# A change to a kernel

A Trainium2 kernel in raw Bass. Each change is traced through the code before it is run; then its result is given, and at the end why.

## The inputs

From the reference program:

~~~python
D_MODEL = 1024
BATCH = 1
SEQ = 256
DEPTH = 1
GRID_W = 64
CTX_LEN = 256
RMS_EPS = 1e-6
N_MOD = 6
NA_HEADS = 8
NA_HEAD_DIM = 64
NA_WIDTH = NA_HEADS * NA_HEAD_DIM
WIN_ROWS = 8
WIN_COLS = 16
NA_QCB = 16
NA_KCB = 32
HG_HEADS = 4
HG_DK = 128
HG_DV = 128
HG_KEY_WIDTH = HG_HEADS * HG_DK
HG_WIDTH = HG_HEADS * HG_DV
HG_CHUNK = 64
GQA_Q_HEADS = 8
GQA_KV_HEADS = 2
GQA_HEAD_DIM = 64
GQA_Q_WIDTH = GQA_Q_HEADS * GQA_HEAD_DIM
GQA_KV_WIDTH = GQA_KV_HEADS * GQA_HEAD_DIM
GQA_BLOCK = 128
ROPE_THETA = 10000.0
N_BRANCHES = 3
BRANCH_W = 512
N_GROUPS = 4
EXPERTS_PER_GROUP = 4
N_EXPERTS = N_GROUPS * EXPERTS_PER_GROUP
TOP_K = 2
EXPERT_HIDDEN = 512
IN_SPLITS = (NA_WIDTH, NA_WIDTH, NA_WIDTH,
             HG_KEY_WIDTH, HG_KEY_WIDTH, HG_KEY_WIDTH, HG_WIDTH, HG_WIDTH,
             GQA_Q_WIDTH, GQA_KV_WIDTH, GQA_KV_WIDTH,
             D_MODEL, D_MODEL, D_MODEL)
kernel_name = 'hybrid_na_hgrn2_gqa_hmoe_dit'
_drawn_inputs = setup_inputs
def setup_inputs(seed: int = 0) -> dict:
    key = jax.random.key(seed)
    ks = iter(jax.random.split(key, 32))
    d = D_MODEL
    def nrm(shape, s):
        return jax.random.normal(next(ks), shape, jnp.float32) * s
    return {
        'x': nrm((BATCH, SEQ, d), 1.0),
        'c': nrm((BATCH, d), 1.0),
        'ctx': nrm((BATCH, CTX_LEN, d), 1.0),
        'c_ctx': nrm((d,), 1.0),
        'w_ada': nrm((DEPTH, d, N_MOD * d), 0.5 * d ** -0.5),
        'b_ada': nrm((DEPTH, N_MOD * d), 0.02),
        'g_mix': 1.0 + nrm((DEPTH, d), 0.1),
        'g_ffn': 1.0 + nrm((DEPTH, d), 0.1),
        'w_in': nrm((DEPTH, d, IN_COLS), d ** -0.5),
        'na_rpb': nrm((DEPTH, NA_HEADS, 2 * WIN_ROWS - 1, 2 * WIN_COLS - 1), 0.1),
        'hg_lb_logits': nrm((DEPTH, 2, HG_KEY_WIDTH), 1.0),
        'hg_norm_g': 1.0 + nrm((DEPTH, HG_DV), 0.1),
        'gqa_qnorm_g': 1.0 + nrm((DEPTH, GQA_HEAD_DIM), 0.1),
        'gqa_knorm_g': 1.0 + nrm((DEPTH, GQA_HEAD_DIM), 0.1),
        'w_branch': nrm((DEPTH, N_BRANCHES, BRANCH_W, d), BRANCH_W ** -0.5),
        'w_out': nrm((DEPTH, d, d), d ** -0.5),
        'w_group_router': nrm((DEPTH, d, N_GROUPS), d ** -0.5),
        'b_group_router': nrm((DEPTH, N_GROUPS), 0.01),
        'w_expert_router': nrm((DEPTH, d, N_EXPERTS), d ** -0.5),
        'b_expert_router': nrm((DEPTH, N_EXPERTS), 0.01),
        'w_exp_gate': nrm((DEPTH, N_EXPERTS, d, EXPERT_HIDDEN), d ** -0.5),
        'w_exp_up': nrm((DEPTH, N_EXPERTS, d, EXPERT_HIDDEN), d ** -0.5),
        'w_exp_down': nrm((DEPTH, N_EXPERTS, EXPERT_HIDDEN, d), EXPERT_HIDDEN ** -0.5),
        'g_final': 1.0 + nrm((d,), 0.1),
    }
def setup_inputs(seed=0):
    import zlib
    import numpy as np
    out = dict(_drawn_inputs(seed))
    spreads = {}
    factors = {'b_ada': 3.642,
     'g_mix': 2.972,
     'na_rpb': 8.0,
     'hg_norm_g': 4.031,
     'gqa_qnorm_g': 8.0,
     'gqa_knorm_g': 8.0,
     'b_group_router': 53.874,
     'b_expert_router': 64.0,
     'g_ffn': 4.481}
    for name, (base, spread) in spreads.items():
        noise = np.random.default_rng([zlib.crc32(name.encode()), seed]).standard_normal(out[name].shape)
        drawn = base * np.exp(spread * noise) if base else spread * noise
        out[name] = jnp.asarray(drawn.astype(out[name].dtype))
    for name, factor in factors.items():
        out[name] = (out[name] * factor).astype(out[name].dtype)
    return out
~~~

## The kernel

This version passes the check below. Parts that the changes do not touch are left out, as marked.

~~~python
import numpy as np
import concourse.bass as bass
from concourse import mybir
from concourse.alu_op_type import AluOpType as ALU
from contextlib import ExitStack
F32 = mybir.dt.float32
I32 = mybir.dt.int32
I8 = mybir.dt.int8
U32 = mybir.dt.uint32
ACT = mybir.ActivationFunctionType
AX = mybir.AxisListType
P = 128
D = 1024
KD = D // P
L = 256
# ... lines 16 to 19 left out
HD = 64
NH = 8
HGH = 4
# ... lines 23 to 37 left out
FRONT = ["ff", "fb", "hq", "hg", "hi", "nk", "nq", "nv", "gq", "gkv"]
FRONT += [f"gate{i}" for i in range(6)]
FRONT += ["br0", "br1", "br2", "out0", "out1"]
FSLOTS = 3
SLOTS = 10
SLOT = 4096
RING_SLOTS = (3, 4, 5, 6, 7, 0, 9, 8, 1, 2)
LAP = 2 * len(RING_SLOTS) + 3
# ... lines 46 to 49 left out
SLOT_OF = [n % FSLOTS for n in range(len(FRONT))]
USES = [len([n for n in range(1, len(FRONT)) if SLOT_OF[n] == s]) for s in range(FSLOTS)]
MIXES = 4
# ... lines 53 to 60 stand in the diff
    else:
        n = 2
    return [(name, i, "dve" if name[:2] in ("br", "ou") else "act") for i in range(n)]
FILLS = [f for g in FRONT if g[:3] != "out" for f in group_fills(g)]
# ... lines 65 to 84 stand in the diff
FILLER_AT = {i: [] for i in range(STEPS)}
for _i, _n in enumerate(FILLER):
    FILLER_AT[_i * STEPS // len(FILLER)].append(_n)
G_STEP = [i for i in range(STEPS) if fill_no("gkv", 1) in FILLER_AT[i]][0]
GATE_FILLS = fill_no("gate5", 1)
LEVELS = 8
# ... lines 91 to 101 left out
def shared_no(name, i=0):
    return SHARED.index((name, i))
def build(nc, d):
    ctx = ExitStack()
    with ctx:
        TOTAL = 56470
# ... lines 108 to 113 stand in the diff
        route_bank = (banks[7], banks[6])
        def at(start, *dims):
            n = int(np.prod(dims))
            v = sb[:, start:start + n]
            if len(dims) == 2:
                v = v.rearrange("p (a b) -> p a b", b=dims[1])
            if len(dims) == 3:
                v = v.rearrange("p (a b c) -> p a b c", b=dims[1], c=dims[2])
            return v
        slot = [at(i * SLOT, SLOT) for i in range(9)]
        A0 = FSLOTS * SLOT
        na_k = at(A0, 4, 2 * L)
# ... lines 126 to 131 stand in the diff
        probs = at(A0 + 9216, 2, 512)
        probsT = at(A0 + 8192, 2, 512)
        ada_mix = [at(o, KD, 512) for o in (A0, A0 + SLOT, A0 + 2 * SLOT)]
        gkv = at(A0 + 11264, 4, 256)
        B0 = A0 + 3 * SLOT
        hT = at(B0, KD, 2 * L)
        F0 = B0 + 4096
        T_lat = at(F0, 8, L)
        forget = at(F0, 2, 8, L)
# ... lines 141 to 146 stand in the diff
        o_sb, o_tmp = at(F0, 4, L), at(F0 + 1024, 4, L)
        b_rows = at(F0, 2, 512)
        C0 = F0 + 8192
# ... lines 150 to 152 left out
        v_hg = at(C0 + 2048, 4, 512)
        x_nat = at(C0 + 2048, NT, D)
        ada_rows = at(C0 + 2048, 2, 512)
        AT = at(C0 + 4096, 4, 512)
# ... lines 157 to 159 left out
        g_sq = at(C0 + 4096, 1536)
# ... lines 161 to 170 left out
        na_q = at(C0 + 9216, 4, L)
# ... lines 172 to 177 stand in the diff
        S_now = [at(C0 + 12288 + 256 * i, NT, P) for i in range(2)]
# ... lines 179 to 190 left out
        def sm(name):
            o, dims = SM[name]
            return small[:, o:o + int(np.prod(dims))] if len(dims) == 1 else at(E0 + o, *dims)
# ... lines 194 to 205 left out
        lb_e, lb_p = keep(8), keep(8)
        warm = keep(1)
        g_ms = keep(24)
        nmax = keep(32)
        sums = keep(32)
# ... lines 211 to 231 left out
        ada_part = [spare[:, i, :] for i in range(2)]
# ... lines 233 to 248 left out
        def sem(name):
            return ctx.enter_context(nc.semaphore(name))
        x_in = [sem(f"x_in{i}") for i in range(4)]
        mix_in, ff_in = [sem(f"mix_in{i}") for i in range(MIXES)], [sem(f"ff_in{i}") for i in range(4)]
        first_in = sem("first_small_in")
        mix_ready, mix_out = sem("mix_ready"), sem("mix_out")
# ... lines 255 to 257 left out
        w_in_ = [sem(f"weights_in{i}") for i in range(FSLOTS)]
        place_in = [sem(f"place_in{i}") for i in range(LAP)]
# ... lines 260 to 276 stand in the diff
        sig_gates = sem("sig_gates")
# ... lines 278 to 302 left out
        part_sum, fin_bias_ready, fin_root, fin_rec = [sem(n) for n in ("part_sum", "fin_bias_ready", "fin_root", "fin_rec")]
# ... lines 304 to 314 stand in the diff
            first, n = u % LAP, 512 * len(b)
            if first < 2 * len(RING_SLOTS):
                start = 2048 * (first % 2) + 512 * b[0]
                return slot[RING_SLOTS[first // 2]][:, start:start + n]
# ... lines 319 to 332 left out
        def _(sp):
# ... lines 334 to 356 left out
            for g in range(MIXES):
                sp.dma_start(ada_mix[g].rearrange("p a b -> p (a b)"), d["ada_mix"][g, :, :]).then_inc(mix_in[g], 16)
                cols = slice(1024 * g, 1024 * g + 1024)
                sp.dma_start(slot[0][:, cols], d["front_w"][0, :, cols]).then_inc(ff_in[g], 16)
# ... lines 361 to 363 left out
            for n, name in enumerate(FRONT):
                if name == "ff":
                    continue
                if earlier(n):
                    sp.wait_ge(fill_ready, multiplied(FRONT[earlier(n)[-1]]))
# ... lines 369 to 376 left out
                if name == "out0":
                    load_both(3)
                    sp.wait_ge(routes_ready, 1)
                    sp.wait_ge(gqa_ready, 1)
# ... lines 381 to 385 left out
                s = SLOT_OF[n]
                sp.dma_start(slot[s][:, 0:cols], d["front_w"][n, :, 0:cols]).then_inc(w_in_[s], 16)
                if name == "hq":
                    sp.wait_ge(ones_set, 1)
# ... lines 390 to 402 stand in the diff
                    sp.dma_start(row5.rearrange("p (a b) -> p a b", a=2), d["b_rows"][:, 2:4, :]).then_inc(row5_in, 16)
                    sp.dma_start(x_nat, d["x_nat"]).then_inc(xnat_in, 16)
            sp.wait_ge(out_by["dve"], 4)
            load_unit(9)
            sp.wait_ge(fill_ready, multiplied("br2"))
            load_both(5)
            load_both(6)
            sp.wait_ge(out_by["dve"], 12)
            load_both(7)
            sp.wait_ge(fill_ready, multiplied("out0"))
# ... lines 413 to 444 left out
        def _(pool):
            steps = [0]
            def link(ins):
                steps[0] += 1
                ins.then_inc(p_step, 1)
                pool.wait_ge(p_step, steps[0])
            pool.wait_ge(small_in, 16)
            for c_, s_, g in ((qcos, qsin, "gqn"), (kcos, ksin, "gkn")):
                gn = sm(g).unsqueeze(1).broadcast_to([P, NT, HD])
                gs = sm(g + "_swapped").unsqueeze(1).broadcast_to([P, NT, HD])
# ... lines 455 to 462 stand in the diff
                    pool.wait_ge(xy_ready, LEVELS + 2)
                if q == 4 * PARTS:
                    pool.wait_ge(shared_out, shared_no("kc", 3) + 1)
                w = ada_part[q % 2].rearrange("p (k c) -> p k c", k=PART_K)
# ... lines 467 to 472 left out
                ins.then_inc(ada_part_used, 1)
                pool.wait_ge(ada_part_used, q + 1)
                if q % PARTS == PARTS - 1:
                    pool.sem_inc(ada_summed, 1)
            pool.wait_ge(g_tab, 1)
            pool.wait_ge(g_rec, 1)
# ... lines 479 to 519 left out
        def _(act):
            act.dma_start(cvec, d["cvec"]).then_inc(c_in, 16)
            act.dma_start(small[:, 0:SMALL_FIRST], d["small_w"][:, 0:SMALL_FIRST]).then_inc(first_in, 16)
            for k in range(0, KD, 2):
                act.wait_ge(x_in[k // 2], 16)
                act.activation(sq[:, k, :], hT[:, k, :], ACT.Square).then_inc(sq_by["act"], 1)
# ... lines 526 to 531 left out
            act.activation(rstd_row, pv_bank[:, :], ACT.Sqrt, bias=sm("eps"), scale=1.0 / D).then_inc(rms_root, 1)
            for g in range(MIXES):
                act.wait_ge(mix_ready, g + 1)
# ... lines 535 to 542 stand in the diff
                ps = banks[BANK_OF[n]]
                act.wait_ge(fill_ready, n + 1)
                two = ps[:, :].rearrange("p (a b) -> p a b", a=2)
                done = out_by["act"]
                if name in ("ff", "fb"):
                    act.activation(forget[:, :, 4 * (name == "fb") + i, :], two, ACT.Sigmoid).then_inc(done, 1)
                elif name in ("hq", "hg"):
# ... lines 550 to 565 stand in the diff
                    act.activation(gkv[:, 2 * i:2 * i + 2, :], two, ACT.Copy).then_inc(done, 1)
                elif name[:4] == "gate":
                    c = 4 * int(name[4:]) + 2 * i
                    if c == 0:
                        act.wait_ge(shared_out, shared_no("s0", 1) + 1)
                    act.activation(gates[:, c:c + 2, :], two, ACT.Copy).then_inc(done, 1)
            def level_keys(v):
                m = 1 << (v - 1)
# ... lines 574 to 591 stand in the diff
                               shared[shared_no("osq", i) % 2][:, :].rearrange("p (a b) -> p a b", a=2),
                               ACT.Sqrt, bias=sm("eps"), scale=1.0 / P).then_inc(shared_out, 1)
            for i in range(STEPS):
                for e in range(2):
# ... lines 596 to 598 left out
                    act.activation(probs[:, e, :], score[e][:, :], ACT.Exp, bias=nmax[:, 2 * i + e:2 * i + e + 1],
                                   accum_out=sums[:, 2 * i + e:2 * i + e + 1]).then_inc(exp_ready, 1)
# ... lines 601 to 608 stand in the diff
                               ACT.Sigmoid).then_inc(sig_gates, 1)
            act.activation(stat[:, 4:5], sm("eps"), ACT.Sqrt)
            for t in range(NT):
                for i in range(2):
# ... lines 613 to 622 left out
                    if i == 0:
                        act.activation(x1_bias[:, t:t + 1], x1_part[:, u:u + 1], ACT.Identity, bias=sm("eps"),
                                       scale=1.0 / D).then_inc(x1_bias_ready, 1)
                act.wait_ge(x1_bias_ready, t + 1)
                act.activation(stat[:, t:t + 1], x1_part[:, u:u + 1], ACT.Sqrt, bias=x1_bias[:, t:t + 1],
                               scale=1.0 / D).then_inc(x1_root, 1)
            act.wait_ge(x1_rec, NT)
            act.wait_ge(xT_ready, 2 * NT + 1)
            act.activation(x_nat[:, 1, :], x_nat[:, 1, :], ACT.Copy, scale=x1_inv[:, 1:2]).then_inc(xn_ready, 1)
            act.wait_ge(gexp_in, 1)
            act.activation(r_eg, r_eg, ACT.Exp).then_inc(gexp_out, 1)
            act.wait_ge(gexp_in, 2)
            act.activation(r_d, r_d, ACT.Exp).then_inc(gexp_out, 1)
            def pair(n):
                act.wait_ge(gate_ready, n + 1)
                act.wait_ge(he_ready, n)
                act.activation(sl, banks[2][:, :], ACT.Silu).then_inc(silu_ready, 1)
# ... lines 640 to 662 left out
            for t in range(NT):
# ... lines 664 to 667 left out
                act.activation(stat[:, 2 + t:3 + t], fin_part[:, NT + t:NT + t + 1], ACT.Sqrt, bias=fin_bias[:, t:t + 1],
                               scale=1.0 / D).then_inc(fin_root, 1)
# ... lines 670 to 677 left out
        def _(pe):
            def take_slot(n):
                pe.wait_ge(w_in_[SLOT_OF[n]], 16 * len([m for m in earlier(n) + [n] if m]))
            def lhs(w, k, c, width=512):
                return w[:, k * width + c:k * width + c + P]
            def fill(n, ks=range(KD)):
                name, i, _ = FILLS[n]
                ps = banks[BANK_OF[n]]
# ... lines 686 to 696 stand in the diff
                    for c in range(2):
# ... lines 698 to 704 stand in the diff
                elif name == "gkv":
                    for c in range(2):
                        for k in range(KD):
                            t = 2 * i + c
                            ins = pe.matmul(ps[:, c * 256:(c + 1) * 256], hT[:, k, t * P:(t + 1) * P],
                                            w[:, k * 256:(k + 1) * 256], start=(k == 0), stop=(k == KD - 1))
                elif name[:2] == "br":
                    b = int(name[2])
                    src = (aT, bT, cT)[b]
                    for c in range(2):
                        for k in range(4):
                            ins = pe.matmul(ps[:, c * L:(c + 1) * L], lhs(w, k, (2 * i + c) * P, D), src[:, k, :],
                                            start=(k == 0), stop=(k == 3))
                elif name[:3] == "out":
                    for k in ks:
                        if name == "out0" and i == 0 and k % 2 == 0:
                            pe.wait_ge(out_by["dve"], 8 + k // 2 + 1)
                        ins = pe.matmul(ps[:, :], yT[:, k, i * P:(i + 1) * P], w[:, k * 512:(k + 1) * 512],
                                        start=(k == 0), stop=(k == KD - 1))
# ... lines 724 to 729 stand in the diff
                return shared[n % 2]
            def level(v):
                pe.wait_ge(xy_ready, v + 1)
                pe.wait_ge(k_level_ready, v)
                for t in range(NT):
                    ps = take_shared(shared_no(f"lev{v}", t))
                    for h in range(HGH):
                        o = h * L + t * P
                        if v == 0:
                            kk, qq = k_both[:, h, t * P:(t + 1) * P], QR[:, h, t * P:(t + 1) * P]
                        else:
                            kk = k_level[:, h, t * P:(t + 1) * P]
                            qq = two_halves(A0 + 7168 + HALF + o, HALF, 1 << (v - 1), P)
                        ins = pe.matmul(ps[:, h * P:(h + 1) * P], kk, qq, start=True, stop=True)
                    ins.then_inc(shared_ready, 1)
            def across():
                pe.wait_ge(xy_ready, LEVELS + 1)
# ... lines 747 to 753 left out
            def ctx_keys(parts):
                pe.wait_ge(kc_ready, 1)
                for q in parts:
# ... lines 757 to 759 left out
                        ins = pe.transpose(ps[:, h * P:(h + 1) * P], Kc[:, dr * 4 + h, t * P:(t + 1) * P], ident)
# ... lines 761 to 767 stand in the diff
                        for t in range(NT):
                            ins = pe.matmul(ps[:, h * P:(h + 1) * P], kc_tile(dr, t, h), v_hg[:, NT + t, h * P:(h + 1) * P],
# ... lines 770 to 774 left out
            def outputs():
                pe.wait_ge(xy_ready, LEVELS + 2)
# ... lines 777 to 796 left out
            def turn_gqa_queries():
                pe.wait_ge(gqa_ready, 1)
                for i in range(2):
                    ps = take_shared(shared_no("gqT", i))
                    for r in range(2):
                        for t in range(NT):
                            src = gq[:, t, (2 * i + r) * P:(2 * i + r + 1) * P]
# ... lines 804 to 810 left out
            def ada_turn(g):
                pe.wait_ge(ada_summed, POOLED.index(g) + 1)
                ps = take_shared(shared_no("ada", g))
                src = ada_place(g)
# ... lines 815 to 829 left out
            def turn_probs(i):
                for e in range(2):
# ... lines 832 to 834 left out
                        ins = pe.transpose(ps[:, c * P:(c + 1) * P], probs[:, e, c * P:(c + 1) * P], ident)
# ... lines 836 to 841 stand in the diff
                for j in range(4):
                    for e in range(2):
                        v = na_v[:, j, (2 * c + e) * HD:(2 * c + e + 1) * HD] if kind == "na" else \
                            gkv[:, j, P + e * HD:P + (e + 1) * HD]
# ... lines 846 to 848 left out
            def mix(g):
                pe.wait_ge(mix_in[g], 16)
                if g > 1:
                    pe.wait_ge(mix_out, g - 1)
# ... lines 853 to 857 left out
            def mix_turn(g):
                pe.wait_ge(mix_out, g + 1)
# ... lines 860 to 879 left out
            for k in range(KD):
                g = k // MIX_K
                pe.wait_ge(h_ready, k + 1)
                if k % 2 == 0:
                    pe.wait_ge(ff_in[k // 2], 16)
                for i in range(4):
# ... lines 886 to 893 left out
                    if k == KD - 1:
                        ins.then_inc(fill_ready, 1)
            pe.wait_ge(small_in, 16)
            for n in range(4, fill_no("hg", 1)):
                fill(n)
# ... lines 899 to 920 stand in the diff
                scores(i)
# ... lines 922 to 1152 left out
        def _(dve):
            steps = [0]
            def link(ins):
                steps[0] += 1
                ins.then_inc(v_step, 1)
                dve.wait_ge(v_step, steps[0])
# ... lines 1159 to 1168 left out
            def add_ada(g):
                n = shared_no("ada", g)
                ps = shared_wait(n)
                if g in ROW_GROUPS:
# ... lines 1173 to 1175 left out
                    dst = row2[:, 512 * r:512 * r + 512]
                    dve.tensor_tensor(dst, ps[:, :], b_rows[:, r, :], ALU.add).then_inc(shared_out, 1)
                else:
                    parts, dst = ps[:, :].rearrange("p (c q) -> p c q", c=4), mod[:, 4 * g:4 * g + 4, 0]
                    dve.tensor_reduce(dst, parts, AX.X, ALU.add).then_inc(shared_out, 1)
            b_ada = sm("b_ada")
            dve.wait_ge(first_in, 16)
            for g in range(MIXES):
# ... lines 1184 to 1189 left out
                dve.sem_inc(shared_out, 1)
                both = mod[:, 0:2 * KD, :].rearrange("p (a b) s -> p a b s", a=2)[:, :, ks, :]
                bias = b_ada[:, 0:2 * KD].rearrange("p (a b) -> p a b", a=2)[:, :, ks].unsqueeze(3).broadcast_to([P, 2, MIX_K, 2])
# ... lines 1193 to 1196 left out
                for k in range(KD)[ks]:
                    for s in range(2):
                        ins = dve.tensor_scalar(hT[:, k, s * L:(s + 1) * L], hT[:, k, s * L:(s + 1) * L],
                                                A_mix[:, k, s:s + 1], mod[:, k, s:s + 1], ALU.mult, ALU.add)
# ... lines 1201 to 1208 stand in the diff
            link(dve.tensor_scalar(span, lower, -1.0, 1.0, ALU.mult, ALU.add))
            for dr in range(2):
                name = ("ff", "fb")[dr]
                for h in range(HGH):
                    j = dr * 4 + h
                    dve.wait_ge(out_by["act"], emptied(fill_no(name, h))[1])
# ... lines 1215 to 1221 left out
                for h in range(HGH):
                    j = dr * 4 + h
                    dst = kcn[:, j, :]
# ... lines 1225 to 1234 left out
            dve.sem_inc(kc_ready, 1)
            dve.tensor_tensor(k_both, Y[:, 0:4, :], X[:, 4:8, :], ALU.add)
            dve.wait_ge(out_by["act"], emptied(fill_no("hq", 1))[1])
            dve.tensor_tensor(QR, QR, sig_q, ALU.mult).then_inc(silu_hg, 1)
            dve.wait_ge(silu_hg, 1)
# ... lines 1240 to 1247 left out
            dve.tensor_tensor(bT, bT, sig_g, ALU.mult).then_inc(silu_hg, 1)
            def products(v):
                for t in range(NT):
                    n = shared_no(f"lev{v}", t)
                    ps = shared_wait(n)[:, :].rearrange("p (h t) -> p h t", h=HGH)
                    dst = AT[:, t, :].rearrange("p (h t) -> p h t", h=HGH)
                    if v == 0:
                        m = ident.unsqueeze(1).broadcast_to([P, HGH, P])
                        dve.tensor_tensor(dst, ps, m, ALU.mult).then_inc(shared_out, 1)
                    else:
                        m = masks[:, v - 1, :].unsqueeze(1).broadcast_to([P, HGH, P])
                        dve.wait_ge(shared_out, n - 1)
                        dve.copy_predicated(dst, m, ps).then_inc(shared_out, 1)
            def join(v):
# ... lines 1262 to 1267 left out
                left = pairs[:, :, 0:1].broadcast_to([P, nb, m])
                right = pairs[:, :, 1:2].broadcast_to([P, nb, m])
                dve.tensor_tensor(xv[:, :, 1, :], xv[:, :, 1, :], left, ALU.mult)
                ins = dve.tensor_tensor(yv[:, :, 0, :], yv[:, :, 0, :], right, ALU.mult)
                if v < LEVELS:
                    ins.then_inc(xy_ready, 1)
                    dve.tensor_tensor(T_of[v], pairs[:, :, 0], pairs[:, :, 1], ALU.mult).then_inc(v_step, 1)
# ... lines 1275 to 1278 left out
            T_of = [at(F0, 2048)]
            for v in range(1, LEVELS):
# ... lines 1281 to 1286 stand in the diff
                products(v)
# ... lines 1288 to 1293 stand in the diff
                shared_copy(shared_no("lev8", dr), AT[:, NT + dr, :])
            dve.wait_ge(v_step, steps[0])
            dve.wait_ge(xy_ready, LEVELS + 1)
# ... lines 1297 to 1302 stand in the diff
                dve.reciprocal(half, half).then_inc(o_rec, 1)
# ... lines 1304 to 1312 left out
            def gqa_squares():
                wait_emptied(dve, fill_no("gkv", 1))
                q = gq.rearrange("p t n -> p (t n)")
# ... lines 1316 to 1324 stand in the diff
                kind, t, c = UNITS[i]
                if i == 0:
                    dve.wait_ge(bias_in, 16)
                for e in range(2):
# ... lines 1329 to 1335 left out
                    dve.tensor_reduce(nmax[:, u:u + 1], s[:, :], AX.X, ALU.max, negate=True).then_inc(max_ready, 1)
# ... lines 1337 to 1342 left out
            def values_out(k):
                dve.wait_ge(pv_ready, 4 * (k + 1))
                dst = (aT if k < 2 else cT)[:, :, (k % 2) * P:(k % 2 + 1) * P]
                dve.tensor_copy(dst, pv_bank[:, :].rearrange("p (c q) -> p c q", c=4)).then_inc(pv_out, 1)
# ... lines 1347 to 1652 left out
def level_masks():
    i = np.arange(P)
    out = np.zeros((P, LEVELS - 1, P), np.int8)
    for v in range(LEVELS - 1):
        m = 1 << v
        same = (i[:, None] // (2 * m)) == (i[None, :] // (2 * m))
        right = (i // m) % 2 == 1
# ... lines 1660 to 1751 left out
~~~

## The check

Each version is built for the chip and then run in the instruction-level simulator with its race detector on. The run must end, and the outputs must be finite and agree with the reference within bounds. A version can fail by a data race, a semaphore race, a deadlock, NaN or inf, wrong values, a read of memory that it has not written, or a refusal by the build. The simulator fills memory that was never written with NaN and refuses most reads of bytes that still belong to an earlier tile. The race detector takes semaphore waits and drains, with what follows from them, as order. Queue order serves between TensorE's matmuls and transposes, except in the row-tile case below; on another engine it does not order a compute instruction's write after an earlier compute instruction's read, whatever the distance. It also counts as data races, when nothing orders them, two engines on one PSUM bank and 32-partition quadrant, reads included; two matmuls from different row tiles of one tiling mode into one bank and quadrant; and two Pool instructions in which different Q7 cores both read or both write the same 16 partitions, the cores being counted from each operand's start partition. A wait on an engine's compute instruction covers its earlier compute instructions. Most reads of SBUF or PSUM bytes last written under another tensor's name are refused, padding included.

## Change 1, to the kernel above

~~~diff
--- before.py
+++ after.py
@@ -53,8 +53,18 @@
 MIX_K = KD // MIXES
 def earlier(n):
     return [m for m in range(n) if SLOT_OF[m] == SLOT_OF[n]]
+SEVEN = ("hi", "nk", "nv")
+PRODUCTS = 7
+def product_no(name, last):
+    return PRODUCTS * SEVEN.index(name) + last
+def sums_no(name, last):
+    return 7 * SEVEN.index(name) + last
+def operand_no(name, last):
+    return 1 + 4 * SEVEN.index(name) + last
 def group_fills(name):
-    if name in ("ff", "fb", "hi", "nk", "nv"):
+    if name in SEVEN:
+        return [(name, 0, "sums")]
+    if name in ("ff", "fb"):
         n = 4
     elif name[:2] in ("br",):
         n = 4
@@ -65,20 +75,21 @@
 FILLS += [(f"out{i}", t, "dve") for t in range(NT) for i in range(2)]
 PBANKS = 3
 WARM = (7, 4, 1, 3)
-BANK_OF = [7 if f[:2] == ("ff", 3) else n % PBANKS for n, f in enumerate(FILLS)]
+BANK_OF = [{("ff", 3): 7, ("nq", 0): 0, ("nq", 1): 2}.get(f[:2], n % PBANKS) for n, f in enumerate(FILLS)]
 ROW_GROUPS = (4, 5, 10, 11)
 POOLED = (6, 7, 8, 9, 4, 5, 10, 11)
 LOOP_SUMS = 6
 PARTS = 4
 PART_K = KD // PARTS
-PARTS_AFTER = ("hq", "hg", "hi", "nk", "nq", "nv", "gq", "gkv")
+PARTS_BEHIND = {name: range(4 * i, 4 * i + 4) for i, name in enumerate(("hq", "hg", "hi", "nk", "nq", "nv"))}
+PARTS_BEHIND["gq"], PARTS_BEHIND["gate0"] = range(24, 26), range(26, 32)
 def fill_no(name, i=0):
     return [f[:2] for f in FILLS].index((name, i))
 def multiplied(name):
     return max(n for n, f in enumerate(FILLS) if f[0] == name) + 1
 def emptied(n):
     who = FILLS[n][2]
-    return who, sum(f[2] == who for f in FILLS[:n + 1])
+    return who, (7 if who == "sums" else 1) * sum(f[2] == who for f in FILLS[:n + 1])
 UNITS = [(k, t, c) for k in ("na", "gq") for t in range(NT) for c in range(4)]
 STEPS = len(UNITS)
 FILLER = [n for n in range(fill_no("gq"), fill_no("br0"))]
@@ -108,6 +119,7 @@
         sb = ctx.enter_context(nc.sbuf_tensor("sb", [P, TOTAL], F32))
         banks = [ctx.enter_context(nc.psum_tensor(f"bank{i}", [P, 512], F32)) for i in range(8)]
         proj = banks[0:3]
+        part_bank = {2: banks[5], 6: banks[2], 7: banks[6], 5: banks[7]}
         shared = banks[3:5]
         score = banks[5:7]
         pv_bank = banks[7]
@@ -126,6 +138,7 @@
         na_v = at(A0 + 2048, 4, 512)
         sig_q, sig_g = at(A0 + 2048, 4, L), at(A0 + 3072, 4, L)
         na_bias = at(A0 + 4096, NH, RB * GRID)
+        x_sums = [at(A0 + 4096 + 1024 * i, 4, L) for i in range(3)]
         Y = at(A0 + 7168, 8, L)
         X = at(A0 + 9216, 8, L)
         HALF = HGH * L
@@ -141,6 +154,8 @@
         ada_mix.append(at(F0, KD, 512))
         sq = at(F0 + SLOT, KD, 512)
         F_ctx = at(F0 + 2048, 8, L)
+        w_sums = {"hi": [at(A0 + 1024 * i, 4, L) for i in range(2)]}
+        w_sums["nk"] = w_sums["nv"] = [at(F0 + 2048 + 1024 * i, 4, L) for i in range(2)]
         Kc = at(F0 + 4096, 8, L)
         kcn = at(F0 + 6144, 8, L)
         gates = at(F0 + 2048, 3 * KD, L)
@@ -172,6 +187,7 @@
         aT = na_q
         slot.append(at(C0 + 8192, SLOT))
         gq = at(C0 + 10240, NT, 512)
+        x_sums.append(at(C0 + 10240, 4, L))
         gqT = at(C0 + 11264, 4, L)
         cT = gqT
         gkT = at(C0 + 12288, 512)
@@ -260,17 +276,19 @@
         pass_in = [sem(f"pass_in{m}") for m in range(3)]
         ada_in, ada_part_used, ada_summed = [sem("ada_in0"), sem("ada_in1")], sem("ada_part_used"), sem("ada_summed")
         fill_ready = sem("fill_ready")
-        out_by = {"act": sem("fill_out_act"), "dve": sem("fill_out_dve")}
+        out_by = {"act": sem("fill_out_act"), "dve": sem("fill_out_dve"), "sums": sem("fill_out_sums")}
         shared_ready, shared_out = sem("shared_ready"), sem("shared_out")
         rms_ready, rms_root, c_ready = sem("rms_ready"), sem("rms_root"), sem("c_ready")
         h_ready = sem("h_ready")
+        sums_ready = sem("operand_sums_ready")
+        part_ready, part_copied = sem("part_products_ready"), sem("part_products_copied")
         ones_set = sem("ones_set")
-        lb_in, lb_ready = sem("lb_in"), sem("lb_ready")
+        for_root, rooted = sem("for_table_function"), sem("table_function_done")
         silu_hg = sem("silu_hg")
         kc_ready = sem("kc_ready")
         xy_ready, k_level_ready = sem("xy_ready"), sem("k_level_ready")
         o_sq, o_rec, b_ready = sem("o_sq"), sem("o_rec"), sem("b_ready")
-        g_sum, g_root, g_rec, gqa_ready = sem("g_sum"), sem("g_root"), sem("g_rec"), sem("gqa_ready")
+        g_rec, gqa_ready = sem("g_rec"), sem("gqa_ready")
         g_tab = sem("g_tab")
         scores_ready, max_ready, exp_ready = sem("scores_ready"), sem("max_ready"), sem("exp_ready")
         norm_ready, pv_ready, pv_out = sem("norm_ready"), sem("pv_ready"), sem("pv_out")
@@ -304,11 +322,24 @@
         later_passes = sem("later_passes")
         xg_ready, stored = sem("xg_ready_pool"), sem("stored")
         fin_by = {"act": sem("fin_ready_act"), "dve": sem("fin_ready_dve")}
-        v_step, p_step, a_step = sem("vector_step"), sem("pool_step"), sem("scalar_step")
+        v_step, p_step = sem("vector_step"), sem("pool_step")
         block = ctx.enter_context(nc.Block())
         def wait_emptied(eng, n):
             who, count_ = emptied(n)
             eng.wait_ge(out_by[who], count_)
+        def w_part(name, fh, kh):
+            w = slot[SLOT_OF[FRONT.index(name)]].rearrange("p (k f) -> p k f", f=512)
+            return w[:, 4 * kh:4 * kh + 4, 256 * fh:256 * fh + 256]
+        def x_part(kh, th):
+            return hT[:, 4 * kh:4 * kh + 4, L * th:L * th + L]
+        def out_part(name, fh, th):
+            if name == "nk":
+                return na_k[:, 2 * fh:2 * fh + 2, L * th:L * th + L]
+            return (v_hg if name == "hi" else na_v)[:, 2 * th:2 * th + 2, 256 * fh:256 * fh + 256]
+        def product_bank(name, m):
+            if m in part_bank:
+                return part_bank[m]
+            return banks[(m == 4) != (name != "hi")]
         def ada_place(g):
             return ada_sum[g]
         def blocks_of(u, b):
@@ -390,13 +421,13 @@
                     for q in range(2 * NT):
                         sp.dma_start(d["y_rows"][q * P:q * P + P, :].rearrange("p (a b) -> p a b", b=256),
                                      zeros.unsqueeze(1).broadcast_to([P, 4, 256])).then_inc(rows_cleared, 16)
-                if name == "nq":
+                if name == "gkv":
+                    sp.wait_ge(part_ready, product_no("nv", 6))
                     sp.dma_start(na_bias, d["na_bias"]).then_inc(bias_in, 16)
-                if name in PARTS_AFTER:
-                    for q in range(PARTS * PARTS_AFTER.index(name), PARTS * PARTS_AFTER.index(name) + PARTS):
-                        if q > 1:
-                            sp.wait_ge(ada_part_used, q - 1)
-                        sp.dma_start(ada_part[q % 2], d["ada_w"][q, :, :]).then_inc(ada_in[q % 2], 16)
+                for q in PARTS_BEHIND.get(name, ()):
+                    if q > 1:
+                        sp.wait_ge(ada_part_used, q - 1)
+                    sp.dma_start(ada_part[q % 2], d["ada_w"][q, :, :]).then_inc(ada_in[q % 2], 16)
                 if name == "gate2":
                     sp.wait_ge(b_ready, 1)
                     sp.dma_start(b_rows, d["b_rows"][:, 0:2, :]).then_inc(brow_in, 16)
@@ -455,8 +486,43 @@
                 pool.tensor_tensor(c_, sm("cos"), gn, ALU.mult)
                 last = pool.tensor_tensor(s_, sm("sin"), gs, ALU.mult)
             last.then_inc(g_tab, 1)
+            pool.wait_ge(h_ready, KD)
+            link(pool.tensor_tensor(x_sums[0], x_part(0, 1), x_part(0, 0), ALU.subtract))
+            link(pool.tensor_tensor(x_sums[1], x_part(1, 1), x_sums[0], ALU.subtract))
+            pool.tensor_tensor(x_sums[2], x_part(1, 0), x_sums[1], ALU.subtract)
+            pool.tensor_tensor(x_sums[3], x_part(1, 1), x_part(0, 1), ALU.subtract).then_inc(sums_ready, 1)
+            def weight_sums(name):
+                s = w_sums[name]
+                g = FRONT.index(name)
+                pool.wait_ge(w_in_[SLOT_OF[g]], 16 * len([m for m in earlier(g) + [g] if m]))
+                if name == "nk":
+                    pool.wait_ge(kc_ready, 1)
+                if name == "nv":
+                    pool.wait_ge(part_ready, product_no("nk", 7))
+                pool.tensor_tensor(s[0], w_part(name, 1, 0), w_part(name, 1, 1), ALU.add).then_inc(sums_ready, 1)
+                pool.wait_ge(sums_ready, operand_no(name, 1))
+                pool.tensor_tensor(s[1], s[0], w_part(name, 0, 0), ALU.subtract).then_inc(sums_ready, 1)
+                pool.tensor_tensor(w_part(name, 1, 0), w_part(name, 0, 0), w_part(name, 1, 0), ALU.subtract)\
+                    .then_inc(sums_ready, 1)
+            def last_weight_sum(name):
+                pool.wait_ge(part_ready, product_no(name, 3))
+                pool.wait_ge(sums_ready, operand_no(name, 3))
+                pool.tensor_tensor(w_part(name, 0, 1), w_part(name, 0, 1), w_sums[name][1], ALU.subtract)\
+                    .then_inc(sums_ready, 1)
             pool.wait_ge(c_ready, 1)
             for q in range(PARTS * len(POOLED)):
+                if q == 9:
+                    weight_sums("hi")
+                if q == 12:
+                    last_weight_sum("hi")
+                if q == 14:
+                    weight_sums("nk")
+                if q == 16:
+                    last_weight_sum("nk")
+                if q == 20:
+                    weight_sums("nv")
+                if q == 24:
+                    last_weight_sum("nv")
                 g, k0 = POOLED[q // PARTS], q % PARTS * PART_K
                 pool.wait_ge(ada_in[q % 2], 16 * (q // 2 + 1))
                 if q == LOOP_SUMS * PARTS:
@@ -535,8 +601,8 @@
                 if g > 1:
                     act.wait_ge(shared_ready, shared_no("mix", g - 2) + 1)
                 act.activation(ada_rows[:, g % 2, :], score[g % 2][:, :], ACT.Copy).then_inc(mix_out, 1)
-            act.wait_ge(lb_in, 1)
-            act.activation(lb_e, lb_e, ACT.Exp).then_inc(lb_ready, 1)
+            act.wait_ge(for_root, 1)
+            act.activation(lb_e, lb_e, ACT.Exp).then_inc(rooted, 1)
             def fill(n):
                 name, i, who = FILLS[n]
                 assert who == "act"
@@ -550,16 +616,8 @@
                     raw, sig = (QR, sig_q) if name == "hq" else (bT, sig_g)
                     act.activation(raw[:, 2 * i:2 * i + 2, :], two, ACT.Copy)
                     act.activation(sig[:, 2 * i:2 * i + 2, :], two, ACT.Sigmoid).then_inc(done, 1)
-                elif name == "hi":
-                    act.activation(v_hg[:, i, :], ps[:, :], ACT.Copy).then_inc(done, 1)
-                elif name == "nk":
-                    act.activation(na_k[:, i, :], ps[:, :], ACT.Copy).then_inc(done, 1)
                 elif name == "nq":
                     act.activation(na_q[:, 2 * i:2 * i + 2, :], two, ACT.Copy, scale=QSCALE).then_inc(done, 1)
-                elif name == "nv":
-                    if i == 0:
-                        act.wait_ge(silu_hg, 2)
-                    act.activation(na_v[:, i, :], ps[:, :], ACT.Copy).then_inc(done, 1)
                 elif name == "gq":
                     act.activation(gq[:, i, :], ps[:, :], ACT.Copy).then_inc(done, 1)
                 elif name == "gkv":
@@ -574,18 +632,27 @@
                 act.wait_ge(xy_ready, v + 1)
                 dst = k_level.rearrange("p h l -> p (h l)").rearrange("p (b s m) -> p b s m", s=2, m=m)
                 act.activation(dst, two_halves(A0 + 7168, 3 * HALF, m, HALF), ACT.Copy).then_inc(k_level_ready, 1)
+            def copy_first(name):
+                act.wait_ge(part_ready, product_no(name, 1))
+                if name == "nv":
+                    act.wait_ge(silu_hg, 2)
+                act.activation(out_part(name, 0, 0), product_bank(name, 1)[:, :].rearrange("p (a b) -> p a b", a=2),
+                               ACT.Copy).then_inc(part_copied, 1)
             for n in range(fill_no("hi")):
                 fill(n)
             level_keys(1)
             for v in range(LEVELS):
                 if 0 < v < LEVELS - 1:
                     level_keys(v + 1)
-                fill(fill_no("hi", v) if v < 4 else fill_no("nk", v - 4))
-            for n in range(fill_no("nq"), fill_no("nv", 2) + 1):
-                fill(n)
+                if v == 1:
+                    copy_first("hi")
+                if v == 4:
+                    copy_first("nk")
+            fill(fill_no("nq", 0))
+            fill(fill_no("nq", 1))
+            copy_first("nv")
             act.wait_ge(shared_out, shared_no("o", 1) + 1)
             act.activation(o_tmp, o_sb, ACT.Square).then_inc(o_sq, 1)
-            fill(fill_no("nv", 3))
             for i in range(2):
                 act.wait_ge(shared_ready, shared_no("osq", i) + 1)
                 act.activation(o_tmp[:, 2 * i:2 * i + 2, :],
@@ -601,8 +668,8 @@
                 for n in FILLER_AT[i]:
                     fill(n)
                 if i == G_STEP:
-                    act.wait_ge(g_sum, 1)
-                    act.activation(g_ms, g_ms, ACT.Sqrt, bias=sm("eps"), scale=1.0 / HD).then_inc(g_root, 1)
+                    act.wait_ge(for_root, 2)
+                    act.activation(g_ms, g_ms, ACT.Sqrt, bias=sm("eps"), scale=1.0 / HD).then_inc(rooted, 1)
             act.wait_ge(out_by["act"], emptied(GATE_FILLS)[1])
             for b in range(3):
                 act.activation(gates[:, b * KD:(b + 1) * KD, :], gates[:, b * KD:(b + 1) * KD, :],
@@ -686,11 +753,13 @@
                 before = [m for m in range(n) if BANK_OF[m] == BANK_OF[n]]
                 if before and ks[0] == 0:
                     wait_emptied(pe, before[-1])
+                if (name, i) in (("nq", 1), ("gq", 0), ("gq", 1)):
+                    wait_emptied(pe, fill_no("nk" if name == "nq" else "nv"))
                 g = FRONT.index(name)
                 w = slot[SLOT_OF[g]]
                 if i == 0:
                     take_slot(g)
-                if name in ("fb", "nk"):
+                if name == "fb":
                     for k in range(KD):
                         ins = pe.matmul(ps[:, :], lhs(w, k, i * P), hT[:, k, :], start=(k == 0), stop=(k == KD - 1))
                 elif name in ("hq", "hg", "nq") or name[:4] == "gate":
@@ -698,7 +767,7 @@
                         for k in range(KD):
                             ins = pe.matmul(ps[:, c * L:(c + 1) * L], lhs(w, k, (2 * i + c) * P), hT[:, k, 0:L],
                                             start=(k == 0), stop=(k == KD - 1))
-                elif name in ("hi", "nv", "gq"):
+                elif name == "gq":
                     for k in range(KD):
                         ins = pe.matmul(ps[:, :], hT[:, k, i * P:(i + 1) * P], w[:, k * 512:(k + 1) * 512],
                                         start=(k == 0), stop=(k == KD - 1))
@@ -724,6 +793,46 @@
                 if ks[-1] < KD - 1:
                     return
                 ins.then_inc(fill_ready, 1)
+            def part_product(name, m, w, x):
+                for c in range(2):
+                    o = product_bank(name, m)[:, c * L:(c + 1) * L]
+                    for k in range(4):
+                        own = slice(c * P, (c + 1) * P)
+                        left, right = (w[:, k, own], x[:, k, :]) if name == "nk" else (x[:, k, own], w[:, k, :])
+                        ins = pe.matmul(o, left, right, start=(k == 0), stop=(k == 3))
+                return ins.then_inc(part_ready, 1)
+            def first(name):
+                take_slot(FRONT.index(name))
+                if name == "hi":
+                    wait_emptied(pe, fill_no("hg", 1))
+                    pe.wait_ge(mix_out, MIXES)
+                if name == "nk":
+                    pe.wait_ge(out_by["sums"], sums_no("hi", 4))
+                if name == "nv":
+                    wait_emptied(pe, fill_no("nk"))
+                part_product(name, 1, w_part(name, 0, 0), x_part(0, 0))
+            def fourth(name):
+                pe.wait_ge(sums_ready, 1)
+                if name == "nk":
+                    wait_emptied(pe, fill_no("hi"))
+                if name == "nv":
+                    wait_emptied(pe, fill_no("nq", 1))
+                part_product(name, 4, w_part(name, 1, 1), x_sums[2])
+            def second(name):
+                part_product(name, 2, w_part(name, 0, 1), x_part(1, 0))
+            def sixth(name):
+                pe.wait_ge(sums_ready, operand_no(name, 2))
+                part_product(name, 6, w_sums[name][1], x_sums[1])
+            def seventh(name):
+                pe.wait_ge(sums_ready, operand_no(name, 3))
+                part_product(name, 7, w_part(name, 1, 0), x_sums[3])
+            def fifth(name):
+                part_product(name, 5, w_sums[name][0], x_sums[0])
+            def third(name):
+                pe.wait_ge(sums_ready, operand_no(name, 4))
+                pe.wait_ge(part_copied, SEVEN.index(name) + 1)
+                part_product(name, 3, w_part(name, 0, 1), x_part(1, 1))
+                pe.sem_inc(fill_ready, 1)
             def take_shared(n):
                 if n >= 2:
                     pe.wait_ge(shared_out, n - 1)
@@ -761,7 +870,7 @@
                     ins.then_inc(shared_ready, 1)
             def ctx_state():
                 pe.wait_ge(shared_out, shared_no("kc", 3) + 1)
-                wait_emptied(pe, fill_no("hi", 3))
+                wait_emptied(pe, fill_no("hi"))
                 for dr in range(2):
                     ps = take_shared(shared_no("s0", dr))
                     for h in range(HGH):
@@ -836,6 +945,8 @@
                     ins.then_inc(shared_ready, 1)
             def values(i):
                 kind, t, c = UNITS[i]
+                if i == 0:
+                    wait_emptied(pe, fill_no("nv"))
                 pe.wait_ge(shared_out, shared_no("pT", 2 * i + 1) + 1)
                 if i >= 4 and c == 0:
                     pe.wait_ge(pv_out, i // 4)
@@ -899,22 +1010,43 @@
             ctx_keys((0, 1))
             fill(fill_no("hg", 1))
             ctx_keys((2, 3))
-            for v in range(4):
-                level(v)
-                fill(fill_no("hi", v))
-            for v in range(4, 8):
-                level(v)
-                fill(fill_no("nk", v - 4))
+            level(0)
+            first("hi")
+            fourth("hi")
+            level(1)
+            second("hi")
+            sixth("hi")
+            level(2)
+            seventh("hi")
+            fifth("hi")
+            level(3)
+            third("hi")
+            first("nk")
+            level(4)
+            fourth("nk")
+            second("nk")
+            level(5)
+            sixth("nk")
+            seventh("nk")
+            level(6)
+            fifth("nk")
+            third("nk")
+            level(7)
+            fill(fill_no("nq", 0))
             ctx_state()
-            fill(fill_no("nq", 0))
+            fill(fill_no("nq", 1))
             across()
-            fill(fill_no("nq", 1))
-            fill(fill_no("nv", 0))
+            first("nv")
+            fourth("nv")
+            second("nv")
             outputs()
-            for n in range(fill_no("nv", 1), fill_no("nv", 3) + 1):
-                fill(n)
+            sixth("nv")
+            seventh("nv")
+            fifth("nv")
+            third("nv")
             square_sums()
-            wait_emptied(pe, fill_no("nv", 3))
+            wait_emptied(pe, fill_no("nq", 1))
+            pe.wait_ge(out_by["sums"], sums_no("nv", 3))
             for i in range(STEPS):
                 if i == 2 * 4:
                     pe.wait_ge(shared_out, shared_no("gkT") + 1)
@@ -1201,8 +1333,8 @@
                     ins.then_inc(h_ready, 1)
             dve.wait_ge(small_in, 16)
             lg = sm("lb")
-            dve.tensor_tensor(lb_e, lg, lg, ALU.subtract).then_inc(lb_in, 1)
-            dve.wait_ge(lb_ready, 1)
+            dve.tensor_tensor(lb_e, lg, lg, ALU.subtract).then_inc(for_root, 1)
+            dve.wait_ge(rooted, 1)
             link(dve.reciprocal(lb_p, lb_e))
             link(dve.tensor_tensor(lb_p, lb_e, lb_p, ALU.mult))
             link(dve.tensor_tensor(lower, lb_p, lb_p, ALU.subtract))
@@ -1281,6 +1413,25 @@
                 size = 2048 >> v
                 T_of.append(at(C0 if v % 2 else F0, size))
             T_of.append(at(C0, 2048 >> LEVELS))
+            out_sums = out_by["sums"]
+            def add_product(name, step, m, at_product, dst, src):
+                dve.wait_ge(part_ready, product_no(name, at_product))
+                if step > 1:
+                    dve.wait_ge(out_sums, sums_no(name, step - 1))
+                ps = product_bank(name, m)[:, :].rearrange("p (a b) -> p a b", a=2)
+                dve.tensor_tensor(out_part(name, *dst), ps, out_part(name, *src), ALU.add).then_inc(out_sums, 1)
+            def sums_of_first(name):
+                dve.wait_ge(part_copied, SEVEN.index(name) + 1)
+                add_product(name, 1, 6, 4, (0, 1), (0, 0))
+                add_product(name, 2, 2, 3, (0, 0), (0, 0))
+            def sums_of_seventh(name):
+                add_product(name, 3, 7, 5, (1, 1), (0, 1))
+                add_product(name, 4, 4, 2, (1, 0), (1, 1))
+            def sums_of_fifth(name):
+                add_product(name, 5, 5, 6, (1, 1), (1, 1))
+                add_product(name, 6, 5, 6, (0, 1), (0, 1))
+            def sum_of_third(name):
+                add_product(name, 7, 3, 7, (0, 1), (0, 1))
             dve.wait_ge(masks_in, 16)
             products(0)
             for v in range(1, LEVELS):
@@ -1288,6 +1439,19 @@
                 dve.wait_ge(v_step, steps[0])
                 dve.wait_ge(xy_ready, v + 1)
                 join(v)
+                if v == 2:
+                    sums_of_first("hi")
+                    sums_of_seventh("hi")
+                if v == 3:
+                    sums_of_fifth("hi")
+                    sum_of_third("hi")
+                if v == 5:
+                    sums_of_first("nk")
+                if v == 6:
+                    sums_of_seventh("nk")
+                    sums_of_fifth("nk")
+                if v == LEVELS - 1:
+                    sum_of_third("nk")
             for q in range(2):
                 shared_copy(shared_no("s0", q), S0[:, 4 * q:4 * q + 4, :].rearrange("p a b -> p (a b)"))
             for dr in range(2):
@@ -1297,6 +1461,10 @@
             join(LEVELS)
             for q in range(2):
                 shared_copy(shared_no("o", q), o_sb[:, 2 * q:2 * q + 2, :].rearrange("p a b -> p (a b)"))
+            sums_of_first("nv")
+            sums_of_seventh("nv")
+            sums_of_fifth("nv")
+            sum_of_third("nv")
             def o_reciprocal(i):
                 dve.wait_ge(shared_out, shared_no("osq", i) + 1)
                 half = o_tmp[:, 2 * i:2 * i + 2, :]
@@ -1316,9 +1484,9 @@
                 dve.tensor_tensor(g_sq[:, 0:1024], q, q, ALU.mult)
                 k = gkv[:, :, 0:P]
                 link(dve.tensor_tensor(g_sq[:, 1024:1536].rearrange("p (a b) -> p a b", b=P), k, k, ALU.mult))
-                dve.tensor_reduce(g_ms, g_sq.rearrange("p (a b) -> p a b", b=HD), AX.X, ALU.add).then_inc(g_sum, 1)
+                dve.tensor_reduce(g_ms, g_sq.rearrange("p (a b) -> p a b", b=HD), AX.X, ALU.add).then_inc(for_root, 1)
             def gqa_norms():
-                dve.wait_ge(g_root, 1)
+                dve.wait_ge(rooted, 2)
                 link(dve.reciprocal(g_ms, g_ms))
                 dve.tensor_scalar(g_ms[:, 0:16], g_ms[:, 0:16], QSCALE, None, ALU.mult).then_inc(g_rec, 1)
             def maxima(i):
~~~

### Trace

Step 1. Hunks in order.
- Constants: `SEVEN`, `product_no`, `sums_no`, `operand_no`; hi, nk and nv become one fill each, owner "sums", seven counts each. `BANK_OF` pins nq0 to bank 0 and nq1 to bank 2. `PARTS_BEHIND` replaces `PARTS_AFTER`.
- Buffers: `part_bank`, `x_sums` (A0+4096..7168 and C0+10240), `w_sums` (A0..2048; F0+2048..4096).
- Semaphores: `sums_ready`, `part_ready`, `part_copied`, `for_root`/`rooted`, `out_by["sums"]`.
- SP: the na_bias load moves behind gkv; ada parts are regrouped.
- Pool: operand sums at q = 9, 12, 14, 16, 20, 24.
- Act: hi/nk/nv copies go; `copy_first` comes.
- PE: `part_product` and its seven callers, new interleaving, new waits before nq1, gq0, gq1, scores and `values(0)`.
- DVE: `add_product` steps inside the level loop.

Step 2. Algebra. With A = weight parts and B = x parts: s0 = A21+A22, s1 = s0-A11, then A11-A21 and A12-s1. The x sums are B12-B11, B22-T1, B21-T2 (the negated T4) and B22-B12. DVE forms P1+P6, P1+P2, +P7, +P4, +P5 twice, +P3. The negated T4 turns the usual subtraction of P4 into an addition, so all four quadrants are right. The nk products give (f, t) and the others (t, f), matching `out_part`.

Step 3. Product order on PE is 1, 4, 2, 6, 7, 5, 3. The `at_product` arguments (P6 at 4, P2 at 3, P7 at 5, P4 at 2, P5 at 6, P3 at 7) agree. `operand_no("hi", 1..4)` = 2..5, after one increment for x_sums; Pool makes four per group. These counts close.

Step 4. Is a weight part overwritten too early? `w_part(name, 1, 0)` is rewritten after the wait for `operand_no(name, 1)`, which covers its reader s[0]. `w_part(name, 0, 1)` is rewritten after `product_no(name, 3)`, and P2 is third. Closed for both.

Step 5. Does na_bias overwrite x_sums in use? SP waits `product_no("nv", 6)`; the sixth product is P5, last user of x_sums[0], and the seventh reads hT. Closed. The neighbours of x_sums[3] at C0+10240 are partly in left-out lines; gq itself is filled only after nv is emptied.

Step 6. Deadlock? Pool q=9 needs parts 0..8; part 8 follows the hi load. q=12 needs product 3 of hi; q=16 product 3 of nk; q=24 product 3 of nv, asked before the `xy_ready` wait at q=24. SP stops after gkv until nv's sixth product, whose operands come at q=20 from parts up to 19. No cycle appears.

Step 7. PSUM banks for hi. P1 is in bank 0, P4 in 1, P2 in 5, P6 in 2, P7 in 6, P5 in 7, P3 in 0. `first("hi")` waits for hg1 emptied and for `mix_out`, freeing 0, 1, 2, 5, 6. P3 waits `part_copied`. Closed.

Step 8. Banks for nk. `banks[(m == 4) != (name != "hi")]` gives P1 and P3 bank 1, and P4 bank 0. P1 waits sums 4 (hi's P4 read). P4 waits sums 7. P3 waits `part_copied` 2. Closed so far. DVE reads nk's P4 from bank 0 in step 4 of nk, sum 11, inside `sums_of_seventh("nk")` at v == 6.

Step 9. Who holds nq0 off bank 0? FILLS: ff 0..3, fb 4..7, hq 8..9, hg 10..11, hi 12, nk 13, nq 14..15. nq0 is in bank 0. `before` for bank 0 ends at n=12 (12 % 3 = 0; nk's 13 is bank 1), so `wait_emptied(pe, before[-1])` asks for sums 7, hi's end. The extra wait lists `("nq", 1), ("gq", 0), ("gq", 1)`, not ("nq", 0). Nothing direct asks for sum 11.

Step 10. Does an indirect order cover it? PE runs `fifth("nk")`, `third("nk")`, `level(7)`, then nq0. `third` waits operands and `part_copied` 2, both independent of step 4. `level(7)` waits `xy_ready` 8. DVE waits `xy_ready >= v + 1` just before `join(v)`, and each join below LEVELS increments once, so join(v) yields v+2: join(6) yields 8 and join(7) yields 9, the value `across()` asks as LEVELS+1. On DVE, join(6) precedes `sums_of_seventh("nk")`. So 8 is reached before step 4 is even issued.

Step 11. Other waits in `level(7)`: `k_level_ready` 7 comes from act after `xy_ready` 8, without DVE's step 4 behind it. `take_shared` asks `shared_out` for n-1, the lev6 products, which DVE makes before join(6). `take_slot` for nq depends on a load gated by hg and by Pool q up to 13, all before this. No edge leads from DVE's step 4 to nq0's first matmul.

Step 12. Consequence: DVE's read of bank 0 (nk P4) and PE's write of nq0 into the same bank and quadrants are unordered. The PSUM page calls for a semaphore guard by bank and quadrant, and on chip it is a collision; if nq0 lands first, P4 is also lost.

Step 13. Remaining places. nq1 waits for nk emptied before bank 2. nv's P1 waits nk emptied, its P4 waits nq1 emptied. Scores wait sums 17, freeing banks 5 and 6; `values(0)` waits for nv complete, freeing bank 7. `pe.sem_inc(fill_ready, 1)` follows P3 without a wait on it. For hi and nk the Pool chain orders the slot reload anyway. For nv, the gate0 load into slot 1 leans on this increment alone in the printed lines; the PSUM page says a sequencer increment is no completion signal for a matmul. That is a second possible race.

Step 14. Weighing: arithmetic, counts and progress hold. The missing order on bank 0 between nk's P4 sum and nq0 is met first, and the nv slot reload comes later. The forecast is a data race.

Verdict before the run: it fails with a data race (chance of passing: 12 in 100).

### Result

The version failed with a data race.

~~~text
PsumBankConflict: PSUM bank conflict (core 0): PE WRITE(bank0) and the earlier DVE READ(bank0) both use PSUM bank 0, partitions 0-31, and nothing orders them: the earlier instruction is DVE instruction #133 and engine PE is only synchronized with DVE instructions through #130.
Prior Instruction I-3902 : DVE TensorTensor wait:S[fill_out_sums]>=10 out=[dt.float32@sb_set+13312:[[56470, 128], [512, 2], [1, 256]]] in=[dt.float32@bank0_set:[[512, 128], [1, 512]], dt.float32@sb_set+13568:[[56470, 128], [512, 2], [1, 256]]] op=AluOpType.add  update:S[fill_out_sums]++1
Current Instruction I-1629 :  PE Matmult wait:S[weights_in0]>=32 out=[dt.float32@bank0_set:[[512, 128], [1, 256]]] in=[dt.float32@sb_set+24576:[[56470, 128], [1, 256]], dt.float32@sb_set:[[56470, 128], [1, 128]]] start_tensor_calc=True stop_tensor_calc=False tile_size=(128, 128) tile_position=(0, 0) 
~~~

## Trying a fix

Steps 9 to 12 found this: I-3902 is nk's step 4, waiting for sum 10 and reading `bank0`; I-1629 is nq0's first matmul. PE must wait for sum 11. Step 13's nv slot reload needs product 21, so SP's existing `part_ready` wait is raised too.

~~~diff
--- before.py
+++ after.py
@@ -423,5 +423,5 @@
                                      zeros.unsqueeze(1).broadcast_to([P, 4, 256])).then_inc(rows_cleared, 16)
                 if name == "gkv":
-                    sp.wait_ge(part_ready, product_no("nv", 6))
+                    sp.wait_ge(part_ready, product_no("nv", 7))
                     sp.dma_start(na_bias, d["na_bias"]).then_inc(bias_in, 16)
                 for q in PARTS_BEHIND.get(name, ()):
@@ -754,4 +754,6 @@
                 if before and ks[0] == 0:
                     wait_emptied(pe, before[-1])
+                if (name, i) == ("nq", 0):
+                    pe.wait_ge(out_by["sums"], sums_no("nk", 4))
                 if (name, i) in (("nq", 1), ("gq", 0), ("gq", 1)):
                     wait_emptied(pe, fill_no("nk" if name == "nq" else "nv"))
~~~

Sum 11 is incremented by the very read of bank 0, and all its products and `level(6)` stand before nq0 on PE, so the wait can end. Product 21 needs Pool's last nv sum, whose parts go up to 23 and are loaded before gkv, so SP cannot lock there. Gate0's load then follows nv's last matmul. The remaining risk is another overlap in left-out lines that the first fault hid. Chance of passing: 82 in 100.

The patched version passed the check.

The run confirms that the patched version passes; it was not run on a chip. The patch cures the bank 0 fault and gives up overlap between nq0 and DVE's fourth nk sum. The raised SP wait also holds back `na_bias` and later loads until nv's last product, though only gate0's load needs it. That hunk was not tested alone. Another place, which was not run, is a wait on PE for `product_no(name, 7)` just before `pe.sem_inc(fill_ready, 1)`.

## Why change 1 failed

The deciding rule is the check's: two engines on one bank and quadrant need an order. The Trainium skill's PSUM page reports that such an overlap raises a collision error on trn2 and can corrupt the read. A chip whose timing lets them overlap would be harmed (not run). Before the change each nk fill used only its `BANK_OF` bank, so `wait_emptied(pe, before[-1])` covered bank 0's last reader.

The trace in hindsight. The forecast was right. Steps 9 to 11 decided it, and they hold.

The result settles the doubt about nq0 and bank 0, and the patched version's pass bears out steps 2 and 6 on values and progress.

Step 13's second fault, `pe.sem_inc(fill_ready, 1)` guarding the slot reload by gate0, was not reported by the first run. In the patched version SP waits for `product_no("nv", 7)` before it goes on to gate0's load, so the reload no longer leans on that increment. Whether the checker would have objected without that wait is not run. Step 5 rested partly on left-out lines, as it said.

To carry over. When one fill is split into products over several PSUM banks, list every bank each product uses, and check that the next user of each bank is ordered after the last read there, by a wait of its own or by what follows from other waits. A wait taken from the single bank that the fill table records does not show this.
